# A change to a kernel

A Trainium2 kernel in raw Bass. Each change is traced through the code before it is run; then its result is given, and at the end why.

## The inputs

From the reference program:

~~~python
D_MODEL = 1024
BATCH = 1
SEQ = 1024
DEPTH = 1
D_FF = 2816
RMS_EPS = 1e-6
SUBLN_EPS = 1e-5
CONV_WIDTH = 4
DN_HEADS = 8
DN_HEAD_DIM = 64
DN_WIDTH = DN_HEADS * DN_HEAD_DIM
DN_CHUNK = 64
DIFF_HEADS = 4
DIFF_HEAD_DIM = 64
DIFF_V_DIM = 2 * DIFF_HEAD_DIM
DIFF_QK_WIDTH = DIFF_HEADS * 2 * DIFF_HEAD_DIM
DIFF_V_WIDTH = DIFF_HEADS * DIFF_V_DIM
Q_BLOCK = 128
N_BRANCHES = 2
IN_SPLIT_SIZES = (3 * DN_WIDTH, DN_WIDTH, DN_HEADS, DN_HEADS, DIFF_QK_WIDTH, DIFF_QK_WIDTH, DIFF_V_WIDTH, N_BRANCHES * D_MODEL)
W_IN_COLS = sum(IN_SPLIT_SIZES)
kernel_name = "hybrid_gdn_diffattn_macaron"
~~~

The reference program's inputs, by name, type and shape:

~~~text
x: float32 [1, 1024, 1024]
ffn1_norm: float32 [1, 1024]
ffn1_w_gate: float32 [1, 1024, 2816]
ffn1_w_up: float32 [1, 1024, 2816]
ffn1_w_down: float32 [1, 2816, 1024]
mix_norm: float32 [1, 1024]
w_in: float32 [1, 1024, 5648]
conv_qkv: float32 [1, 4, 1536]
dn_a_log: float32 [1, 8]
dn_dt_bias: float32 [1, 8]
dn_out_norm: float32 [1, 64]
diff_lambda_q1: float32 [1, 64]
diff_lambda_k1: float32 [1, 64]
diff_lambda_q2: float32 [1, 64]
diff_lambda_k2: float32 [1, 64]
diff_subln: float32 [1, 128]
w_branch_a: float32 [1, 512, 1024]
w_branch_b: float32 [1, 512, 1024]
w_out: float32 [1, 1024, 1024]
ffn2_norm: float32 [1, 1024]
ffn2_w_gate: float32 [1, 1024, 2816]
ffn2_w_up: float32 [1, 1024, 2816]
ffn2_w_down: float32 [1, 2816, 1024]
final_norm: float32 [1024]
~~~

## The kernel

This version passes the check below. Parts that the changes do not touch are left out, as marked.

~~~python
from contextlib import ExitStack
import concourse.bass as bass
from concourse import mybir
F32 = mybir.dt.float32
F32R = mybir.dt.float32r
ACT = mybir.ActivationFunctionType
ALU = mybir.AluOpType
AX_X = mybir.AxisListType.X
P = 128
D_MODEL = 1024
T = 1024
DC = D_MODEL // P
HALF = 512
NH = T // HALF
D_FF = 2816
FC = D_FF // P
HD = 64
DN_HEADS = 8
HP = DN_HEADS // 2
DN_W = DN_HEADS * HD
CH = 64
NCH = T // CH
DF_HEADS = 4
CONV = 4
# ... lines 25 to 28 left out
OFF_Z = 3 * DN_W
OFF_AB = OFF_Z + DN_W
# ... lines 31 to 35 left out
BETA_ROW = 32
# ... lines 37 to 39 left out
        self.ctx = ctx
        self.n = 0
        self.sems = []
    def sb(self, ctx, name, shape, dt=F32):
        self.n += 1
        return ctx.enter_context(self.nc.sbuf_tensor(f"{name}_{self.n}", shape, dt))
# ... lines 46 to 55 left out
    def sem(self, name):
        self.n += 1
        self.sems.append(self.nc.alloc_semaphore(name=f"{name}_{self.n}"))
        return self.sems[-1]
# ... lines 60 to 63 left out
def three_pass(pe, banks, w_hi, w_lo, x_hi, x_lo, start, stop):
    for h, bank in enumerate(banks):
        pe.matmul(bank, w_hi, x_hi[:, h * HALF:(h + 1) * HALF], start=start, stop=False)
    for h, bank in enumerate(banks):
        pe.matmul(bank, w_hi, x_lo[:, h * HALF:(h + 1) * HALF], start=False, stop=False)
    for h, bank in enumerate(banks):
        last = pe.matmul(bank, w_lo, x_hi[:, h * HALF:(h + 1) * HALF], start=False, stop=stop)
    return last
class Ring:
    def __init__(self, core, ctx, depth):
        self.depth = depth
        self.raw = core.sb(ctx, "w_raw", [P, depth, DC, P])
        self.hi = core.sb(ctx, "w_hi", [P, depth, DC, P], F32R)
        self.lo = core.sb(ctx, "w_lo", [P, depth, DC, P], F32R)
        self.landed = [core.sem(f"w_landed{s}") for s in range(depth)]
        self.hi_made = core.sem("w_hi_made")
        self.lo_made = core.sem("w_lo_made")
def setup_phase(core, a):
# ... lines 82 to 85 left out
    c.n_hi = c.sb(per, "n_hi", [P, DC, T], F32R)
    c.n_lo, c.n_raw = c.sb_shared(per, "n_lo", [P, DC, T])
# ... lines 88 to 98 left out
    with ExitStack() as ctx:
# ... lines 100 to 106 left out
        def _(sp):
# ... lines 108 to 112 left out
            for t in range(T // P):
                if t >= 2:
                    sp.wait_ge(turned, 2 * (t - 1))
                sp.dma_start(xin[:, t % 2, :], xrows[t]).then_inc(slot_in[t % 2], 16)
            sp.wait_ge(gains_in, 64)
# ... lines 118 to 161 left out
class Norm:
    def __init__(self, core, which, rstd, ss, split=True):
        self.core, self.gain, self.rstd, self.ss, self.split = core, core.gains[:, which, :], rstd, ss, split
# ... lines 165 to 171 left out
        self.lo_made = [core.sem("n_lo_even_made"), core.sem("n_lo_odd_made")]
# ... lines 173 to 175 left out
    def root(self, act):
        act.wait_ge(self.summed, 1)
        act.activation(self.rstd[:], self.ss.rearrange("p h t -> p (h t)"), ACT.Sqrt, scale=1.0 / D_MODEL,
                       bias=self.core.eps[:, 0:1]).then_inc(self.rooted, 1)
    def hi_parts(self, act):
        for k in range(DC):
            act.wait_ge(self.scaled, k + 1)
            act.activation(self.core.n_hi[:, k, :], self.core.n_raw[:, k, :], ACT.Copy).then_inc(self.hi_made, 1)
    def pairs(self, dve):
        for k in range(0, DC, 2):
            dve.wait_ge(self.squared, k + 2)
            x = self.core.n_raw[:, k, :]
            dve.tensor_tensor(x, x, self.core.n_raw[:, k + 1, :], ALU.add).then_inc(self.paired, 1)
# ... lines 189 to 195 left out
    def scale(self, dve):
# ... lines 197 to 200 left out
        for k in range(DC):
            dve.scalar_tensor_tensor(out=c.n_raw[:, k, :], in0=c.xT[:, k, :], scalar=self.gain[:, k:k + 1],
                                     in1=self.rstd[:], op0=ALU.mult, op1=ALU.mult).then_inc(self.scaled, 1)
            if self.split and k % 2:
                self.lo_part(dve, k - 1)
    def lo_part(self, engine, k):
        c = self.core
        engine.wait_ge(self.hi_made, k + 1)
        engine.tensor_tensor(c.n_lo[:, k, :], c.n_raw[:, k, :], c.n_hi[:, k, :].bitcast(F32),
                             ALU.subtract).then_inc(self.lo_made[k % 2], 1)
# ... lines 211 to 213 left out
    def wait_chunk(self, pe, k):
        pe.wait_ge(self.lo_made[k % 2], k // 2 + 1)
def output_phase(core, which, out):
# ... lines 217 to 220 left out
    with ExitStack() as ctx:
# ... lines 222 to 226 left out
        norm = Norm(c, which, rstd, ss[:], split=False)
# ... lines 228 to 230 left out
        def _(act):
            norm.squares(act)
            norm.root(act)
            for t in range(T // P):
# ... lines 235 to 238 left out
                act.activation(y[:, t % 2, HALF:], yps[:, k % 4, :], ACT.Copy).then_inc(copied_act, 1)
        @block.tensor
        def _(pe):
            norm.sums(pe)
            pe.wait_ge(norm.scaled, DC)
# ... lines 244 to 262 left out
        def _(sp):
            for t in range(T // P):
                sp.wait_ge(copied, t + 1)
                sp.wait_ge(copied_act, t + 1)
                sp.dma_start(orow[t], y[:, t % 2, :]).then_inc(slot_out[t % 2], 16)
            sp.wait_ge(slot_out[0], 16 * (T // P // 2))
            sp.wait_ge(slot_out[1], 16 * (T // P // 2))
def ffn_phase(core, which, w_gate, w_up, w_down):
    nc, c = core.nc, core
    PAIRS = FC // 2
    with ExitStack() as ctx:
        ring = Ring(c, ctx, 3)
# ... lines 275 to 288 left out
        norm = Norm(c, which, sg, ps_u[:])
# ... lines 290 to 293 left out
        slot = lambda k: (k - 2) % 3
# ... lines 295 to 297 left out
        def _(sp):
            def load(i, k, src, first=False):
                if not first:
                    sp.wait_ge(ring.lo_made, tile(i, k) - 2)
                sp.dma_start(ring.raw[:, slot(k)], src).then_inc(ring.landed[slot(k)], 16)
# ... lines 303 to 319 left out
        def _(act):
            def hi(i, k, first=False):
                act.wait_ge(ring.landed[slot(k)], 16 * (rnd(i, k) + 1))
# ... lines 323 to 326 left out
                act.activation(ring.hi[:, slot(k)], ring.raw[:, slot(k)], ACT.Copy).then_inc(ring.hi_made, 1)
# ... lines 328 to 332 left out
            def h_split(i, j):
                act.wait_ge(h_made, 2 * i + j + 1)
                act.activation(h_hi[:, j, :], h_raw[:, j, :], ACT.Copy).then_inc(h_hi_made, 1)
# ... lines 336 to 363 left out
        def _(dve):
            def lo(i, k):
                dve.wait_ge(ring.hi_made, tile(i, k) + 1)
                dve.tensor_tensor(ring.lo[:, slot(k)], ring.raw[:, slot(k)], ring.hi[:, slot(k)].bitcast(F32),
                                  ALU.subtract).then_inc(ring.lo_made, 1)
            def gated(i, j):
                dve.wait_ge(silu_done, 2 * i + j + 1)
                dve.wait_ge(product_done, 4 * i + 2 * j + 2)
                dve.tensor_tensor(h_raw[:, j, :], sg[:], ps_u[:].rearrange("p h t -> p (h t)"),
                                  ALU.mult).then_inc(h_made, 1)
            def h_rest(i, j):
                dve.wait_ge(h_hi_made, 2 * i + j + 1)
                dve.tensor_tensor(h_lo[:, j, :], h_raw[:, j, :], h_hi[:, j, :].bitcast(F32),
                                  ALU.subtract).then_inc(h_lo_made, 1)
            def add_down(i):
                for d in range(DC):
                    dve.wait_ge(down_done, DC * i + d + 1)
                    dve.scalar_tensor_tensor(out=c.xT[:, d, :], in0=ps_d[:, d % 2].rearrange("p h t -> p (h t)"),
                                             scalar=0.5, in1=c.xT[:, d, :], op0=ALU.mult,
                                             op1=ALU.add).then_inc(added, 1)
# ... lines 384 to 411 left out
        def _(pe):
            def gate(i, k, j, first=False):
                if not first:
                    pe.wait_ge(silu_done, 2 * i + j)
                pe.wait_ge(ring.lo_made, tile(i, k) + 1)
                for d in range(DC):
                    if first:
                        norm.wait_chunk(pe, d)
# ... lines 420 to 422 left out
            def up(i, k, j, first=False):
                if not first:
                    pe.wait_ge(h_made, 2 * i + j)
                pe.wait_ge(ring.lo_made, tile(i, k) + 1)
# ... lines 427 to 430 left out
            def down(i, ki, k, first=False):
                pe.wait_ge(ring.lo_made, tile(ki, k + 1) + 1)
# ... lines 433 to 458 left out
def past(engine, sem, value):
    if not (isinstance(value, int) and value <= 0):
        engine.wait_ge(sem, value)
# ... lines 462 to 464 left out
def mixer_setup(core, a, ctx):
    nc, c, per = core.nc, core, core.ctx
    c.masks = c.sb(per, "masks", [P, 7, CH])
    c.sel = c.sb(per, "sel", [BETA_ROW + 2 * DN_HEADS, HP, P])
    c.conv_w = c.sb(per, "conv_w", [P, 3, HP, CONV])
    c.branch_gain = c.sb(per, "branch_gain", [P, 2])
    c.dt_bias = c.sb(per, "dt_bias", [2 * DN_HEADS, 1])
    c.neg_a = c.sb(per, "neg_a", [2 * DN_HEADS, 1])
# ... lines 473 to 480 left out
    cut = c.sem("masks_cut")
# ... lines 482 to 484 left out
    def scalar_part(act):
        for kind in range(3):
            for hp in range(HP):
# ... lines 488 to 498 left out
        act.dma_start(c.dt_bias[0:DN_HEADS, :], a["dn_dt_bias"].rearrange("l h -> h l"),
                     allow_slow_non_contiguous=True).then_inc(loaded, 16)
        act.dma_start(c.neg_a[0:DN_HEADS, :], a["dn_a_log"].rearrange("l h -> h l"),
                     allow_slow_non_contiguous=True).then_inc(loaded, 16)
        act.wait_ge(step, 3)
        act.activation(lam_sum[:, 0:2], lam_sum[:, 0:2], ACT.Exp).then_inc(exped, 1)
        act.wait_ge(loaded, 16 * N_LOADS)
        act.activation(c.neg_a[:], c.neg_a[:], ACT.Exp).then_inc(exped, 1)
    N_LOADS = 3 * HP + 3 + 4 + 2
    def gpsimd_part(pool):
        made = [0]
        def select(view, op, fill, base, pattern, mult):
            pool.wait_ge(cut, made[0])
            pool.affine_select(out=view, in_=view, compare_op=op, fill=fill, base=base, pattern=pattern,
                               channel_multiplier=mult).then_inc(cut, 1)
            made[0] += 1
        pool.memset(wide[:], 1.0).then_inc(cut, 1)
        pool.memset(c.sel[:], 0.0).then_inc(cut, 1)
# ... lines 517 to 524 left out
        view = wide[:, 6, :].rearrange("p (b r) -> p b r", r=CH)
        select(view, ALU.is_ge, 0.0, 0, [[-CH, 2], [0, CH]], 1)
        select(view, ALU.is_ge, 0.0, 0, [[CH, 2], [1, CH]], -1)
        for kind in range(2):
            view = c.sel[BETA_ROW * kind:BETA_ROW * kind + 2 * DN_HEADS].rearrange("r h (b q) -> r h b q", b=2)
            select(view, ALU.not_equal, 1.0, -DN_HEADS * kind, [[-2, HP], [-1, 2], [0, CH]], 1)
    N_CUT = 2 + 18 + 2 + 2
    def clear_part(dve):
        dve.memset(c.dt_bias[:], 0.0).then_inc(cleared, 1)
        dve.memset(c.neg_a[:], 0.0).then_inc(cleared, 1)
# ... lines 535 to 537 left out
    def vector_part(dve):
        dve.wait_ge(loaded, 16 * N_LOADS)
        dve.tensor_scalar(c.branch_gain[:, 1:2], c.branch_gain[:, 1:2], 1.0 - LAM_INIT, None, ALU.mult)
        for m in range(2):
            dve.tensor_tensor(lam_in[:, m, :], lam_in[:, 2 * m, :], lam_in[:, 2 * m + 1, :],
                              ALU.mult).then_inc(step, 1)
            dve.wait_ge(step, m + 1)
        dve.tensor_reduce(lam_sum[:, 0:2], lam_in[:, 0:2, :], AX_X, ALU.add).then_inc(step, 1)
        dve.wait_ge(exped, 1)
        dve.tensor_tensor(lam_sum[:, 2:3], lam_sum[:, 1:2], lam_sum[:, 0:1], ALU.subtract).then_inc(step, 1)
        dve.wait_ge(step, 4)
        dve.tensor_scalar(lam_sum[:, 3:4], lam_sum[:, 2:3], -LAM_INIT, None, ALU.add).then_inc(step, 1)
        dve.wait_ge(lam_ready, 1)
        dve.tensor_copy(c.neg_lam[:], lam_ps[:, 0:1])
        dve.wait_ge(cut, N_CUT)
        dve.tensor_tensor(c.masks[:], wide[:, :, 0:CH], wide[:, :, CH:P], ALU.add)
        dve.wait_ge(exped, 2)
        dve.tensor_scalar(c.neg_a[:], c.neg_a[:], -1.0, None, ALU.mult)
    def tensor_part(pe):
        pe.wait_ge(step, 5)
        pe.matmul(lam_ps[:, 0:1], c.ones[0:1, :], lam_sum[:, 3:4], start=True, stop=True).then_inc(lam_ready, 1)
    return {"clear": clear_part, "gpsimd": gpsimd_part, "vector": vector_part, "scalar": scalar_part,
# ... lines 560 to 569 stand in the diff
def dn_project_phase(core, a, qkv, gc, beta):
    nc, c = core.nc, core
    with ExitStack() as ctx:
        ring = Ring(c, ctx, 3)
        pad = c.sb(ctx, "padded", [P, CONV - 1 + T])
        acc = c.sb(ctx, "conv_acc", [P, T])
        sq = c.sb(ctx, "squares", [P, T])
        root = c.sb(ctx, "root", [P, T])
        ps_x = c.ps(ctx, "ps_proj", [P, 3, NH, HALF])
        ps_s = c.ps(ctx, "ps_sum", [P, NH, HALF])
        projected = c.sem("projected")
        padded = c.sem("padded")
        pad_zero = c.sem("pad_zero")
        conv_step = c.sem("conv_step")
        silu_done = c.sem("silu_done")
        squared = c.sem("squared")
        head_summed = c.sem("head_summed")
        rooted = c.sem("rooted")
        inverted = c.sem("inverted")
# ... lines 589 to 612 stand in the diff
        @block.scalar
        def _(act):
            def hi(i, kind):
                act.wait_ge(ring.landed[kind], 16 * i + 16)
                past(act, projected, 3 * i + kind - 2)
                act.activation(ring.hi[:, kind], ring.raw[:, kind], ACT.Copy).then_inc(ring.hi_made, 1)
            def root_of(i, kind):
                act.wait_ge(head_summed, 2 * i + kind + 1)
                past(act, normed, 2 * i + kind)
                act.activation(root[:], flat(ps_s[:]), ACT.Sqrt, bias=c.eps[:, 0:1]).then_inc(rooted, 1)
            def pair(i, last=False):
                for kind in range(3):
                    if not (last and kind == 2):
                        hi(i + (kind + 2) // 3, (kind + 2) % 3)
                    act.wait_ge(projected, 3 * i + kind + 1)
                    past(act, conv_step, 4 * (3 * i + kind))
                    act.activation(pad[:, CONV - 1:], flat(ps_x[:, kind]), ACT.Copy).then_inc(padded, 1)
                    if kind:
                        root_of(i, kind - 1)
                    wait_apart(act, conv_step, 4 * (3 * i + kind) + 4)
                    act.activation(qkv[kind][:, i, :], acc[:], ACT.Silu).then_inc(silu_done, 1)
                    if kind < 2:
                        past(act, head_summed, 2 * i + kind)
# ... lines 636 to 661 stand in the diff
                dve.wait_ge(ring.hi_made, 3 * i + kind + 1)
                dve.tensor_tensor(ring.lo[:, kind], ring.raw[:, kind], ring.hi[:, kind].bitcast(F32),
                                  ALU.subtract).then_inc(ring.lo_made, 1)
            def normalise(i, kind):
                m = 2 * i + kind
                dve.wait_ge(rooted, m + 1)
                dve.reciprocal(root[:], root[:]).then_inc(inverted, 1)
                dve.wait_ge(inverted, m + 1)
                x = qkv[kind][:, i, :]
                dve.scalar_tensor_tensor(out=x, in0=x, scalar=(HD ** -0.5 if kind == 0 else 1.0), in1=root[:],
                                         op0=ALU.mult, op1=ALU.mult).then_inc(normed, 1)
            def pair(i, last=False):
                for kind in range(3):
                    if not (last and kind == 2):
                        lo(i + (kind + 2) // 3, (kind + 2) % 3)
                    s0 = 4 * (3 * i + kind)
                    w = lambda tap: c.conv_w[:, kind, i, tap:tap + 1]
                    dve.wait_ge(padded, 3 * i + kind + 1)
                    past(dve, silu_done, 3 * i + kind)
                    dve.tensor_scalar(acc[:], pad[:, CONV - 1:], w(CONV - 1), None, ALU.mult).then_inc(conv_step, 1)
                    for tap in range(CONV - 1):
                        dve.wait_ge(conv_step, s0 + tap + 1)
                        dve.scalar_tensor_tensor(out=acc[:], in0=pad[:, tap:tap + T], scalar=w(tap), in1=acc[:],
                                                 op0=ALU.mult, op1=ALU.add).then_inc(conv_step, 1)
                    if kind:
                        normalise(i, kind - 1)
# ... lines 688 to 718 stand in the diff
                for h in range(NH):
                    last = pe.matmul(ps_s[:, h], c.head_ones[:], sq[:, h * HALF:(h + 1) * HALF], start=True, stop=True)
                last.then_inc(head_summed, 1)
            def pair(i):
                tile(i, 0)
                tile(i, 1)
                head_sum(i, 0)
# ... lines 726 to 735 stand in the diff
    R = 2 * DN_HEADS
    C2 = 2
    UN = C2 * HP
    STEPS = NCH // C2
    SM = [P, UN, CH]
    with ExitStack() as ctx:
        sb = lambda name, shape=SM: c.sb(ctx, name, shape)
        kc, qc, vc = sb("kc"), sb("qc"), sb("vc")
        rows = sb("gc_beta_chunk", [BETA_ROW + R, C2 * CH])
        gcc, bcc = rows[0:R, :], rows[BETA_ROW:, :]
        diag = sb("diag", [P, 2, UN, CH])
        col = sb("col", [P, 2, UN])
        expo = sb("expo", [P, 3, UN])
        kb, rel, at, attT = sb("kb"), sb("rel"), sb("at"), sb("attT")
        qd = sb("qd")
        lev = sb("lev", [P, 6, UN, CH])
# ... lines 752 to 754 left out
        vnew, o_nat = sb("vnew", [P, HP, CH]), sb("o_nat")
        S = sb("state", [P, 2, HP, CH])
        psA, psB, psC, psD, psE, psF, psG, psH = (
            c.ps(ctx, f"ps_{n}", SM) for n in ("gc", "k_nat", "v_nat", "att", "AT", "beta", "g", "h"))
        psM, psU, psW = (psE, psH), (psF, psA), (psG, psD)
        s = {n: c.sem(n) for n in (
            "cut", "bcast", "nat", "kb_made", "scored", "decayed", "small_exp", "U_made", "lev_made",
# ... lines 762 to 765 left out
        bc = lambda x: x.unsqueeze(2).broadcast_to([P, x.shape[1], CH])
        over = lambda m: m.unsqueeze(1).broadcast_to([P, UN, CH])
        pair_of = lambda x, m: x[:, :, bass.ts(m, C2 * CH)].rearrange("p h (c s) -> p c h s", c=C2)
        units = lambda x: x[:].rearrange("p (c h) s -> p c h s", c=C2)
        of_chunk = lambda x, i: x[:, i * HP:(i + 1) * HP]
# ... lines 771 to 774 left out
        def _(pool):
            def step(m):
                past(pool, s["scored"], m)
                past(pool, s["q_made"], m)
                sl = bass.ts(m, C2 * CH)
                for i, (dst, src) in enumerate(((gcc, gc[:, sl]), (bcc, beta[:, sl]), (units(kc), pair_of(kT, m)),
                                                (units(qc), pair_of(qT, m)), (units(vc), pair_of(vT, m)))):
                    if i < 3:
                        past(pool, s["cut"], 5 * m + i)
                    pool.tensor_copy(dst, src).then_inc(s["cut"], 1)
# ... lines 785 to 788 left out
        def _(pe):
            def stacked(out, lhs, rhs, start=True, stop=True):
                for h in range(2):
                    r = slice(h * CH, (h + 1) * CH)
                    last = pe.matmul(out[r], lhs[r], rhs[r], start=start, stop=stop)
                return last
            def each(out, lhs, rhs):
                for u in range(out.shape[1]):
                    last = stacked(out[:, u], lhs[:, u], rhs if rhs is c.ident2 else rhs[:, u])
                return last
            def step(m):
                pe.wait_ge(s["cut"], 5 * m + 2)
                past(pe, s["S_made"], C2 * m + 1 if not isinstance(m, int) else 0)
                for kind, row in ((0, gcc), (1, bcc)):
                    pick = c.sel[BETA_ROW * kind:BETA_ROW * kind + R]
                    for u in range(UN):
                        i = u // HP
                        last = pe.matmul((psA, psF)[kind][:, u], pick[:, u % HP], row[:, i * CH:(i + 1) * CH],
                                         start=True, stop=True)
                last.then_inc(s["bcast"], 1)
                past(pe, s["oT_made"], m)
                wait_apart(pe, s["cut"], 5 * m + 5)
# ... lines 811 to 862 left out
        def _(act):
            def step(m):
                act.wait_ge(s["dve"], DV * m + DV_REL)
                act.activation(expo[:], expo[:], ACT.Exp).then_inc(s["small_exp"], 1)
                act.activation(rel[:], rel[:], ACT.Exp).then_inc(s["decayed"], 1)
                act.activation(qd[:], psA[:], ACT.Exp).then_inc(s["small_exp"], 1)
                act.wait_ge(s["W_ps"], m + 1)
                act.activation(W[:], psA[:], ACT.Copy).then_inc(s["W_made"], 1)
                for lv in range(1, LV + 1):
                    for i in range(C2):
                        act.wait_ge(s["M_ps"], C2 * (LV * m + lv - 1) + i + 1)
                        act.activation(of_chunk(M, i), of_chunk(psM[i], i), ACT.Copy).then_inc(s["M_made"], 1)
                for i in range(C2):
                    act.wait_ge(s["wt_ps"], C2 * m + i + 1)
                    act.activation(of_chunk(wtn, i), of_chunk(psM[i], i), ACT.Copy, scale=-1.0).then_inc(s["wt_made"], 1)
                for i in range(C2):
                    act.wait_ge(s["vnew_ps"], C2 * m + i + 1)
                    past(act, s["o_ps"], C2 * m + i)
                    act.activation(vnew[:], of_chunk(psW[i], i), ACT.Copy).then_inc(s["vnew_made"], 1)
                    act.wait_ge(s["o_ps"], C2 * m + i + 1)
                    act.activation(of_chunk(o_nat, i), of_chunk(psU[i], i), ACT.Copy).then_inc(s["o_made"], 1)
# ... lines 884 to 887 left out
        def _(dve):
            def step(m):
# ... lines 890 to 896 left out
                dve.wait_ge(s["cut"], 5 * m + 5)
                dve.tensor_tensor(diag[:, 0], psA[:], over(c.ident2[:]), ALU.mult)
                ordered(dve.tensor_tensor(diag[:, 1], psF[:], over(c.ident2[:]), ALU.mult))
                dve.tensor_tensor(kb[:], kc[:], psF[:], ALU.mult).then_inc(s["kb_made"], 1)
# ... lines 901 to 916 left out
                ordered(dve.tensor_tensor(lev[:, 0], at[:], over(c.masks[:, 0]), ALU.mult))
                own(10)
                dve.tensor_tensor(U[:], over(c.ident2[:]), lev[:, 0], ALU.subtract).then_inc(s["U_made"], 1)
                for lv in range(1, LV + 1):
                    last = dve.tensor_tensor(lev[:, lv], at[:], over(c.masks[:, lv]), ALU.mult)
                last.then_inc(s["lev_made"], 1)
                def rest():
                    ordered(dve.tensor_tensor(attT[:], psD[:], rel[:], ALU.mult))
                    dve.wait_ge(s["small_exp"], 2 * m + 2)
                    ordered(dve.tensor_tensor(bsc[:], col[:, 1], expo[:, 0, :], ALU.mult))
                    dve.tensor_tensor(qd[:], qc[:], qd[:], ALU.mult).then_inc(s["q_made"], 1)
                    yield
                    ordered(dve.tensor_tensor(kd[:], psB[:], bc(expo[:, 1, :]), ALU.mult))
                    ordered(dve.tensor_tensor(vb[:], psC[:], bc(col[:, 1]), ALU.mult))
                    yield
                    own(12)
                    dve.tensor_tensor(kbe[:], psB[:], bc(bsc[:]), ALU.mult).then_inc(s["kbe_made"], 1)
                    yield
                gaps = rest()
                for lv in range(1, LV + 1):
                    if lv <= 3:
                        next(gaps)
                    for i in range(C2):
                        dve.wait_ge(s["step_ps"], C2 * (LV * m + lv - 1) + i + 1)
                        if lv < LV:
                            dve.tensor_tensor(of_chunk(W, i), of_chunk(W, i), of_chunk(psW[i], i), ALU.subtract)
                        dve.tensor_tensor(of_chunk(U, i), of_chunk(U, i), of_chunk(psU[i], i),
                                          ALU.subtract).then_inc(taken[i], 1)
                for i in range(C2):
                    k = C2 * m + i
                    fade = bc(expo[:, 2, i * HP:(i + 1) * HP])
                    after = S[:, 1 - i]
                    past(dve, s["o_ps"], k)
                    dve.wait_ge(s["S_made"], k + 1)
                    dve.tensor_tensor(after, S[:, i], fade, ALU.mult).then_inc(s["S_faded"], 1)
                    dve.wait_ge(s["S_faded"], k + 1)
                    dve.wait_ge(s["dS_ps"], k + 1)
                    dve.tensor_tensor(after, after, of_chunk(psB, i), ALU.add).then_inc(s["S_made"], 1)
# ... lines 955 to 961 left out
def attention_phase(core, a, obT):
# ... lines 963 to 965 left out
    V, Q, K = range(3)
    NT = 3 * DF_HEADS
# ... lines 968 to 972 left out
    with ExitStack() as ctx:
        ring = Ring(c, ctx, 2)
        q, k = c.sb(ctx, "q", [P, 2, T]), c.sb(ctx, "k", [P, 2, T])
        v = c.sb(ctx, "v", [P, 2, NQ, P])
        bias = c.sb(ctx, "bias", [P, T])
# ... lines 978 to 985 left out
        s = {n: c.sem(n) for n in (
            "bias", "projected", "evacuated", "scored", "biased", "maxed", "negated", "exped", "combining",
            "combined", "turned", "taken", "o_ps", "o_made")}
        block = ctx.enter_context(nc.Block())
        kinds = [column_tiles(a["w_in"], off, DF_HEADS) for off in (OFF_V, OFF_Q, OFF_K)]
        flat = lambda x: x.rearrange("p h t -> p (h t)")
# ... lines 992 to 1005 left out
        @block.sync
        def _(sp):
            for t in range(NT):
                past(sp, ring.lo_made, t - 1)
                sp.dma_start(ring.raw[:, t % 2], kinds[t % 3][t // 3]).then_inc(ring.landed[t % 2], 16)
        @block.gpsimd
        def _(pool):
            pool.iota(bias[:], pattern=[[1, T]], base=-(T - P), channel_multiplier=-1,
                      allow_small_or_imprecise_dtypes=True).then_inc(s["bias"], 1)
            pool.wait_ge(s["bias"], 1)
            pool.affine_select(out=bias[:], in_=bias[:], compare_op=ALU.is_ge, fill=NEG, base=T - P,
                               pattern=[[-1, T]], channel_multiplier=1).then_inc(s["bias"], 1)
# ... lines 1018 to 1023 stand in the diff
                for d in range(d0, d1):
                    last = three_pass(pe, [ps_p[:, 0], ps_p[:, 1]], ring.hi[:, t % 2, d], ring.lo[:, t % 2, d],
                                      c.n_hi[:, d], c.n_lo[:, d], d == 0, d == DC - 1)
                if d1 == DC:
                    last.then_inc(s["projected"], 1)
            def turn(number, src, pieces):
                past(pe, s["taken"], number)
                for j in range(pieces):
                    last = pe.transpose(ps_t[:, j], src[:, j * P:(j + 1) * P], c.ident[:])
                last.then_inc(s["turned"], 1)
            def turn_v(h):
                pe.wait_ge(s["evacuated"], 3 * h + V + 1)
                for g in range(2):
                    turn(fill["v", h, g], q[:, h % 2, g * HALF:(g + 1) * HALF], 4)
            def scores(b):
                h, i, n = b // NQ, b % NQ, keys(b)
                pe.wait_ge(s["evacuated"], 3 * h + K + 1)
                past(pe, s["biased"], 2 * b)
                for m in range(2):
                    r = slice(m * HD, (m + 1) * HD)
                    for g in range((n + HALF - 1) // HALF):
                        w = min(HALF, n - g * HALF)
                        last = pe.matmul(ps_s[:, m, g, 0:w], q[r, h % 2, i * P:(i + 1) * P],
                                         k[r, h % 2, g * HALF:g * HALF + w], start=True, stop=True)
                last.then_inc(s["scored"], 1)
            projection(V, 0, DC)
# ... lines 1050 to 1073 stand in the diff
                    last = pe.matmul(ps_o[:, 0:P], v[:, h % 2, kb], pT[:, kb], start=(kb == 0), stop=(kb == i))
                last.then_inc(s["o_ps"], 1)
                if i == 3 and h + 1 < DF_HEADS:
                    turn_v(h + 1)
        @block.scalar
        def _(act):
            def hi(t):
                if t < NT:
                    act.wait_ge(ring.landed[t % 2], 16 * (t // 2) + 16)
                    past(act, s["projected"], t - 1)
                    act.activation(ring.hi[:, t % 2], ring.raw[:, t % 2], ACT.Copy).then_inc(ring.hi_made, 1)
            def evacuate(t):
                h, kind = t // 3, t % 3
                act.wait_ge(s["projected"], t + 1)
                past(act, s["scored"], NQ * (h - 1))
                if kind == Q:
                    act.wait_ge(s["turned"], fill["v", h, 1] + 1)
                act.activation((q, q, k)[kind][:, h % 2], flat(ps_p[:]), ACT.Copy,
                               scale=HD ** -0.5 if kind == Q else 1.0).then_inc(s["evacuated"], 1)
            def exps(b):
                act.wait_ge(s["negated"], b + 1)
                for m in range(2):
                    x = sc[:, b % 2, m, 0:keys(b)]
                    act.activation(x, x, ACT.Exp, bias=neg_max[:, b % 2, m:m + 1],
                                   accum_out=total[:, b % 2, m:m + 1]).then_inc(s["exped"], 1)
            def take_out(b):
                h, i = b // NQ, b % NQ
                act.wait_ge(s["o_ps"], b + 1)
                act.activation(obT[:, h, i * P:(i + 1) * P], ps_o[:, 0:P], ACT.Copy).then_inc(s["o_made"], 1)
# ... lines 1103 to 1108 left out
            for b in range(NB):
# ... lines 1110 to 1117 left out
                for g in range(groups(b)):
                    w = min(4, i + 1 - 4 * g)
                    act.wait_ge(s["turned"], fill[b, g] + 1)
                    past(act, s["o_ps"], b)
                    act.activation(pT[:, 4 * g:4 * g + w], ps_t[:, 0:w], ACT.Copy).then_inc(s["taken"], 1)
# ... lines 1123 to 1128 left out
        def _(dve):
            def lo(t):
                if t < NT:
                    dve.wait_ge(ring.hi_made, t + 1)
                    dve.tensor_tensor(ring.lo[:, t % 2], ring.raw[:, t % 2], ring.hi[:, t % 2].bitcast(F32),
                                      ALU.subtract).then_inc(ring.lo_made, 1)
            def take_v(h):
                past(dve, s["o_ps"], NQ * (h - 1))
# ... lines 1137 to 1139 left out
            def bias_and_max(b):
# ... lines 1141 to 1144 left out
                for m in range(2):
                    dve.scalar_tensor_tensor(out=sc[:, b % 2, m, 0:n], in0=bias[:, T - n:T],
                                             scalar=c.slopes[:, h:h + 1], in1=flat(ps_s[:, m])[:, 0:n],
                                             op0=ALU.mult, op1=ALU.add).then_inc(s["biased"], 1)
# ... lines 1149 to 1151 left out
                dve.tensor_scalar(neg_max[:, b % 2], neg_max[:, b % 2], -1.0, None, ALU.mult).then_inc(s["negated"], 1)
            def combine(b):
# ... lines 1154 to 1158 left out
                dve.tensor_scalar(p2, p2, w[:, 1:2], c.neg_lam[:], ALU.mult, ALU.mult).then_inc(s["combining"], 1)
                dve.wait_ge(s["combining"], 2 * b + 2)
                dve.scalar_tensor_tensor(out=p1, in0=p1, scalar=w[:, 0:1], in1=p2, op0=ALU.mult,
                                         op1=ALU.add).then_inc(s["combined"], 1)
            dve.wait_ge(s["bias"], 2)
# ... lines 1164 to 1178 left out
def branch_norm_phase(core, a, raw, lo_parts, hi_parts):
    nc, c = core.nc, core
    NR = DN_HEADS + DF_HEADS
    NJ = 2 * HP
    steps = [(j // 2, 1 - j % 2) for j in range(NJ)]
    with ExitStack() as ctx:
        ring = Ring(c, ctx, 2)
        sq = c.sb(ctx, "squares", [P, 2, T])
# ... lines 1187 to 1197 left out
        flat = lambda x: x.rearrange("p h t -> p (h t)")
        z_tiles = column_tiles(a["w_in"], OFF_Z, HP)
        @block.sync
        def _(sp):
            for t in range(HP):
                past(sp, ring.lo_made, t - 1)
                sp.dma_start(ring.raw[:, t % 2], z_tiles[t]).then_inc(ring.landed[t % 2], 16)
        @block.tensor
        def _(pe):
            def z(t):
                pe.wait_ge(ring.lo_made, t + 1)
                past(pe, s["value"], 2 * t)
                project(pe, c, ring, t % 2, [ps_z[:, 0], ps_z[:, 1]]).then_inc(s["z_ps"], 1)
# ... lines 1211 to 1235 left out
        def _(act):
            def hi(t):
                act.wait_ge(ring.landed[t % 2], 16 * (t // 2) + 16)
                past(act, s["z_ps"], t - 1)
                act.activation(ring.hi[:, t % 2], ring.raw[:, t % 2], ACT.Copy).then_inc(ring.hi_made, 1)
            for j, (t, b) in enumerate(steps):
                past(act, s["summed"], j - 1)
                act.activation(sq[:, j % 2], raw[b][:, t, :], ACT.Square).then_inc(s["squared"], 1)
# ... lines 1244 to 1247 left out
            for j, (t, b) in enumerate(steps):
                if b == 0:
                    act.wait_ge(s["z_ps"], t + 1)
                    act.activation(flat(ps_z[:]), flat(ps_z[:]), ACT.Silu).then_inc(s["z_gate"], 1)
# ... lines 1252 to 1254 left out
                act.activation(hi_parts[b][:, t, :], val[:, j % 2], ACT.Copy).then_inc(s["hi"], 1)
        @block.vector
        def _(dve):
            def lo(t):
                dve.wait_ge(ring.hi_made, t + 1)
                dve.tensor_tensor(ring.lo[:, t % 2], ring.raw[:, t % 2], ring.hi[:, t % 2].bitcast(F32),
                                  ALU.subtract).then_inc(ring.lo_made, 1)
# ... lines 1262 to 1265 left out
            dve.memset(size[0:DN_HEADS], 1.0 / HD).then_inc(s["cleared"], 1)
            dve.memset(eps[0:DN_HEADS], RMS_EPS).then_inc(s["cleared"], 1)
            for t in range(HP):
# ... lines 1269 to 1271 left out
                dve.memset(collect[:, 2 * t, DN_HEADS + t:DN_HEADS + t + 1], 1.0).then_inc(s["collect"], 1)
            dve.wait_ge(s["collect_turned"], 1)
            dve.tensor_copy(spread[:].rearrange("r j p -> r (j p)"), flat(ps_b[:, 0])[0:NR]).then_inc(s["spread_made"], 1)
# ... lines 1275 to 1278 left out
            dve.tensor_scalar(rstd[:], flat(ps_s[:]), size[:], eps[:], ALU.mult, ALU.add).then_inc(s["mean"], 1)
            dve.wait_ge(s["rooted"], 1)
            dve.reciprocal(rstd[:], rstd[:]).then_inc(s["inverted"], 1)
            def split(j):
                t, b = steps[j]
                dve.wait_ge(s["hi"], j + 1)
                dve.tensor_tensor(lo_parts[b][:, t, :], val[:, j % 2], hi_parts[b][:, t, :].bitcast(F32),
                                  ALU.subtract).then_inc(s["lo"], 1)
            for j, (t, b) in enumerate(steps):
# ... lines 1288 to 1290 left out
                normed = dve.scalar_tensor_tensor(out=out, in0=raw[b][:, t, :], scalar=c.branch_gain[:, b:b + 1],
                                                  in1=flat(ps_b[:, j % 2]), op0=ALU.mult, op1=ALU.mult)
                if b:
                    normed.then_inc(s["value"], 1)
                else:
                    normed.then_inc(s["ungated"], 1)
# ... lines 1297 to 1299 left out
                    dve.tensor_tensor(out, out, flat(ps_z[:]), ALU.mult).then_inc(s["value"], 1)
# ... lines 1301 to 1303 left out
def merge_phase(core, a, o_hi, o_lo):
    nc, c = core.nc, core
    with ExitStack() as ctx:
        ring = Ring(c, ctx, 2)
# ... lines 1308 to 1313 left out
        s = {n: c.sem(n) for n in ("branches", "gates", "sig", "mul", "m_hi", "m_lo", "out_ps", "added")}
        block = ctx.enter_context(nc.Block())
        flat = lambda x: x.rearrange("p h t -> p (h t)")
        gates_a = column_tiles(a["w_in"], OFF_G, DC)
        gates_b = column_tiles(a["w_in"], OFF_G + D_MODEL, DC)
# ... lines 1319 to 1321 left out
        BR, OUT, GA, GB = range(4)
        NO = DC * NH
        def number(d, kind):
# ... lines 1325 to 1332 left out
        def _(sp):
            def load(d, kind, src):
                slot, _ = place(d, kind)
                past(sp, ring.lo_made, number(d, kind) - 1)
                if kind == BR:
                    for b in range(2):
                        sp.dma_start(ring.raw[:, slot, b * KB:(b + 1) * KB], br[b][d]).then_inc(ring.landed[slot], 16)
                else:
                    sp.dma_start(ring.raw[:, slot], src).then_inc(ring.landed[slot], 16)
# ... lines 1342 to 1349 left out
            sp.wait_ge(ring.lo_made, 4 * DC - 2)
            sp.dma_start(ring.raw[:, 1], w_out[DC - 1]).then_inc(ring.landed[1], 16)
        @block.scalar
        def _(act):
            def split(slot, landed):
                act.wait_ge(ring.landed[slot], landed)
                act.activation(ring.hi[:, slot], ring.raw[:, slot], ACT.Copy).then_inc(ring.hi_made, 1)
            def hi(d, kind):
                if kind == BR:
                    past(act, s["gates"], 2 * d - 1)
                elif kind == OUT:
                    act.wait_ge(s["gates"], 2 * d)
                elif kind == GA:
                    past(act, s["branches"], d + 1 if not (isinstance(d, int) and d == 0) else 0)
                elif isinstance(d, int) and d == 0:
# ... lines 1365 to 1368 left out
            def gate(d, b, dst):
                act.wait_ge(s["gates"], 2 * d + b + 1)
                past(act, s["m_lo"], d)
                act.activation(dst[:], flat(ps_w[:, b]), ACT.Sigmoid).then_inc(s["sig"], 1)
            def merged(d):
                act.wait_ge(s["mul"], 3 * d + 3)
                past(act, s["out_ps"], NO * d)
                act.activation(m_hi[:], ga[:], ACT.Copy).then_inc(s["m_hi"], 1)
# ... lines 1377 to 1400 left out
        def _(dve):
            def lo(t, slot):
                dve.wait_ge(ring.hi_made, t + 1)
                dve.tensor_tensor(ring.lo[:, slot], ring.raw[:, slot], ring.hi[:, slot].bitcast(F32),
                                  ALU.subtract).then_inc(ring.lo_made, 1)
            def gated(d, b, dst):
                dve.wait_ge(s["sig"], 2 * d + b + 1)
                dve.tensor_tensor(dst[:], dst[:], flat(ps_y[:, b]), ALU.mult).then_inc(s["mul"], 1)
            def merged(d):
                dve.wait_ge(s["mul"], 3 * d + 2)
                dve.tensor_tensor(ga[:], ga[:], gb[:], ALU.add).then_inc(s["mul"], 1)
            def merged_lo(d):
                dve.wait_ge(s["m_hi"], d + 1)
                dve.tensor_tensor(m_lo[:], ga[:], m_hi[:].bitcast(F32), ALU.subtract).then_inc(s["m_lo"], 1)
            def add_out(d, first, end):
                for e in range(first, end):
                    for h in range(NH):
                        dve.wait_ge(s["out_ps"], NO * d + NH * e + h + 1)
                        x = c.xT[:, e, h * HALF:(h + 1) * HALF]
                        dve.tensor_tensor(x, x, ps_w[:, e % 2, h], ALU.add).then_inc(s["added"], 1)
# ... lines 1421 to 1424 left out
            lo(number(1, BR), 1)
            gated(0, 1, gb)
            merged(0)
            lo(number(1, OUT), 0)
# ... lines 1429 to 1435 left out
                lo(4 * d + 3, 1)
                gated(d, 1, gb)
                merged(d)
                if not last:
                    lo(4 * d + 4, 0)
                merged_lo(d)
            with dve.Fori(1, DC - 1) as d:
                chunk(d)
            chunk(DC - 1, True)
            add_out(DC - 1, 0, DC)
        @block.tensor
        def _(pe):
# ... lines 1448 to 1455 stand in the diff
                                          k == 0, k == KB - 1)
                last.then_inc(s["branches"], 1)
            def gate(d, b):
                slot, _ = place(d, (GA, GB)[b])
                pe.wait_ge(ring.lo_made, number(d, (GA, GB)[b]) + 1)
                past(pe, s["added"], NO * d - 2 * (1 - b))
                project(pe, c, ring, slot, [ps_w[:, b, 0], ps_w[:, b, 1]]).then_inc(s["gates"], 1)
            def out(d, t, slot):
                pe.wait_ge(ring.lo_made, t + 1)
                pe.wait_ge(s["m_lo"], d + 1)
                for e in range(DC):
                    for h in range(NH):
# ... lines 1468 to 1470 left out
                        pe.matmul(bank, ring.hi[:, slot, e], m_hi[:, hs], start=True, stop=False)
                        pe.matmul(bank, ring.hi[:, slot, e], m_lo[:, hs], start=False, stop=False)
                        pe.matmul(bank, ring.lo[:, slot, e], m_hi[:, hs], start=False,
# ... lines 1474 to 1487 left out
def mixer(core, a):
    nc, c = core.nc, core
    with ExitStack() as ctx:
        SH = [P, HP, T]
        q_hi, qT = c.sb_shared(ctx, "oa", SH)
        with ExitStack() as dn:
            kT, vT = c.sb(dn, "kT", SH), c.sb(dn, "vT", SH)
            gc_beta = c.sb(dn, "gc_beta", [BETA_ROW + 2 * DN_HEADS, T])
            gc, beta = gc_beta[0:2 * DN_HEADS, :], gc_beta[BETA_ROW:, :]
            dn_project_phase(c, a, [qT, kT, vT], gc, beta)
            core.end_phase()
            dn_phase(c, [qT, kT, vT], gc, beta)
# ... lines 1500 to 1510 left out
        core = Core(nc, ctx)
# ... lines 1512 to 1520 left out
_INS = ["x", "ffn1_norm", "ffn1_w_gate", "ffn1_w_up", "ffn1_w_down", "mix_norm", "w_in", "conv_qkv",
# ... lines 1522 to 1539 left out
~~~

## The check

Each version is built for the chip and then run in the instruction-level simulator with its race detector on. The run must end, and the outputs must be finite and agree with the reference within bounds. A version can fail by a data race, a semaphore race, a deadlock, NaN or inf, wrong values, a read of memory that it has not written, or a refusal by the build. The simulator fills memory that was never written with NaN and refuses most reads of bytes that still belong to an earlier tile.

## Change 1, to the kernel above

~~~diff
--- before.py
+++ after.py
@@ -560,10 +560,8 @@
             "tensor": tensor_part}
 def column_tiles(w, first, count):
     return w[0, :, first:first + count * P].rearrange("(k p) (f c) -> f p k c", p=P, c=P)
-def project(pe, core, ring, slot, banks, norm=None):
+def project(pe, core, ring, slot, banks):
     for d in range(DC):
-        if norm is not None:
-            norm.wait_chunk(pe, d)
         last = three_pass(pe, banks, ring.hi[:, slot, d], ring.lo[:, slot, d], core.n_hi[:, d], core.n_lo[:, d],
                           d == 0, d == DC - 1)
     return last
@@ -589,24 +587,32 @@
         normed = c.sem("normed")
         gate_step = c.sem("decay_step")
         gate_act = c.sem("decay_act")
+        R = 2 * DN_HEADS
+        ab_raw = c.sb(ctx, "ab_raw", [P, DC, R])
+        ab_hi, ab_lo = c.sb(ctx, "ab_hi", [P, DC, R], F32R), c.sb(ctx, "ab_lo", [P, DC, R], F32R)
+        ab_landed = c.sem("ab_landed")
+        ab_hi_made = c.sem("ab_hi_made")
+        ab_lo_made = c.sem("ab_lo_made")
+        ab_projected = c.sem("ab_projected")
+        z_rows, abs_rows, exp_rows, decay_rows = (x[0:R, i, :] for x, i in (
+            (qkv[0], HP - 1), (qkv[1], HP - 1), (qkv[2], HP - 1), (qkv[2], HP - 2)))
         norm = Norm(c, 1, root, ps_s[:])
         block = ctx.enter_context(nc.Block())
         w_in = a["w_in"]
         kinds = [column_tiles(w_in, kind * DN_W, HP) for kind in range(3)]
-        NT = 3 * HP
         flat = lambda x: x.rearrange("p h t -> p (h t)")
         @block.sync
         def _(sp):
             def load(i, kind):
                 past(sp, ring.lo_made, 3 * i + kind - 2)
                 sp.dma_start(ring.raw[:, kind], kinds[kind][i]).then_inc(ring.landed[kind], 16)
+            sp.dma_start(ab_raw[:], w_in[0, :, OFF_AB:OFF_AB + R].rearrange("(k p) c -> p k c", p=P)).then_inc(
+                ab_landed, 16)
             for kind in range(3):
                 load(0, kind)
             with sp.Fori(1, HP) as i:
                 for kind in range(3):
                     load(i, kind)
-            sp.wait_ge(ring.lo_made, NT - 2)
-            sp.dma_start(ring.raw[:, 0], column_tiles(w_in, OFF_AB, 1)[0]).then_inc(ring.landed[0], 16)
         @block.gpsimd
         def _(pool):
             norm.odd_lo_parts(pool)
@@ -636,26 +642,26 @@
                         wait_apart(act, silu_done, 3 * i + kind + 1)
                         act.activation(sq[:], qkv[kind][:, i, :], ACT.Square).then_inc(squared, 1)
             norm.squares(act)
+            act.wait_ge(ab_landed, 16)
+            act.activation(ab_hi[:], ab_raw[:], ACT.Copy).then_inc(ab_hi_made, 1)
             hi(0, 0)
             norm.root(act)
             hi(0, 1)
             norm.hi_parts(act)
+            ab = flat(ps_x[0:R, 2])
+            act.wait_ge(ab_projected, 1)
+            act.activation(z_rows, ab, ACT.Identity, bias=c.dt_bias[:]).then_inc(gate_act, 1)
+            act.activation(beta, ab, ACT.Sigmoid).then_inc(gate_act, 1)
+            act.wait_ge(gate_act, 1)
+            act.activation(abs_rows, z_rows, ACT.Abs).then_inc(gate_act, 1)
+            act.wait_ge(gate_act, 3)
+            act.activation(exp_rows, abs_rows, ACT.Exp, scale=-1.0).then_inc(gate_act, 1)
+            act.wait_ge(gate_act, 4)
+            act.activation(decay_rows, exp_rows, ACT.Ln, bias=1.0).then_inc(gate_act, 1)
             pair(0)
             with act.Fori(1, HP - 1) as i:
                 pair(i)
             pair(HP - 1, True)
-            R = 2 * DN_HEADS
-            ab = flat(ps_x[0:R, 0])
-            act.wait_ge(projected, NT + 1)
-            act.wait_ge(normed, 2 * HP)
-            act.activation(pad[0:R, 0:T], ab, ACT.Identity, bias=c.dt_bias[:]).then_inc(gate_act, 1)
-            act.activation(beta, ab, ACT.Sigmoid).then_inc(gate_act, 1)
-            act.wait_ge(gate_act, 1)
-            act.activation(acc[0:R, :], pad[0:R, 0:T], ACT.Abs).then_inc(gate_act, 1)
-            act.wait_ge(gate_act, 3)
-            act.activation(sq[0:R, :], acc[0:R, :], ACT.Exp, scale=-1.0).then_inc(gate_act, 1)
-            act.wait_ge(gate_act, 4)
-            act.activation(root[0:R, :], sq[0:R, :], ACT.Ln, bias=1.0).then_inc(gate_act, 1)
         @block.vector
         def _(dve):
             def lo(i, kind):
@@ -688,31 +694,32 @@
             dve.memset(pad[:, 0:CONV - 1], 0.0).then_inc(pad_zero, 1)
             dve.wait_ge(pad_zero, 1)
             norm.pairs(dve)
+            dve.wait_ge(ab_hi_made, 1)
+            dve.tensor_tensor(ab_lo[:], ab_raw[:], ab_hi[:].bitcast(F32), ALU.subtract).then_inc(ab_lo_made, 1)
             lo(0, 0)
             norm.scale(dve)
             lo(0, 1)
+            dve.wait_ge(gate_act, 5)
+            dve.scalar_tensor_tensor(out=decay_rows, in0=z_rows, scalar=0.0, in1=decay_rows, op0=ALU.max,
+                                     op1=ALU.add).then_inc(gate_step, 1)
+            dve.memset(abs_rows, 1.0).then_inc(gate_step, 1)
+            dve.wait_ge(gate_step, 2)
+            dve.memset(abs_rows.rearrange("r (n s) -> r n s", s=CH)[:, :, 0:1], 0.0).then_inc(gate_step, 1)
+            dve.tensor_scalar(decay_rows, decay_rows, c.neg_a[:], None, ALU.mult).then_inc(gate_step, 1)
+            dve.wait_ge(gate_step, 4)
+            dve.tensor_tensor_scan(gc, abs_rows, decay_rows, 0.0, ALU.mult, ALU.add).then_inc(gate_step, 1)
             pair(0)
             with dve.Fori(1, HP - 1) as i:
                 pair(i)
             pair(HP - 1, True)
-            R = 2 * DN_HEADS
-            dve.wait_ge(gate_act, 5)
-            dve.scalar_tensor_tensor(out=root[0:R, :], in0=pad[0:R, 0:T], scalar=0.0, in1=root[0:R, :], op0=ALU.max,
-                                     op1=ALU.add).then_inc(gate_step, 1)
-            dve.memset(acc[0:R, :], 1.0).then_inc(gate_step, 1)
-            dve.wait_ge(gate_step, 2)
-            dve.memset(acc[0:R, :].rearrange("r (n s) -> r n s", s=CH)[:, :, 0:1], 0.0).then_inc(gate_step, 1)
-            dve.tensor_scalar(root[0:R, :], root[0:R, :], c.neg_a[:], None, ALU.mult).then_inc(gate_step, 1)
-            dve.wait_ge(gate_step, 4)
-            dve.tensor_tensor_scan(gc, acc[0:R, :], root[0:R, :], 0.0, ALU.mult, ALU.add)
         @block.tensor
         def _(pe):
             def tile(i, kind):
                 pe.wait_ge(ring.lo_made, 3 * i + kind + 1)
                 past(pe, padded, 3 * i + kind - 2)
-                first = isinstance(i, int) and i + kind == 0
-                project(pe, c, ring, kind, [ps_x[:, kind, 0], ps_x[:, kind, 1]],
-                        norm if first else None).then_inc(projected, 1)
+                if isinstance(i, int) and i == 0 and kind == 2:
+                    pe.wait_ge(gate_act, 2)
+                project(pe, c, ring, kind, [ps_x[:, kind, 0], ps_x[:, kind, 1]]).then_inc(projected, 1)
             def head_sum(i, kind):
                 pe.wait_ge(squared, 2 * i + kind + 1)
                 past(pe, rooted, 2 * i + kind)
@@ -726,10 +733,15 @@
                 tile(i, 2)
                 head_sum(i, 1)
             norm.sums(pe)
+            pe.wait_ge(ab_lo_made, 1)
+            for d in range(DC):
+                norm.wait_chunk(pe, d)
+                last = three_pass(pe, [ps_x[0:R, 2, 0], ps_x[0:R, 2, 1]], ab_hi[:, d], ab_lo[:, d], c.n_hi[:, d],
+                                  c.n_lo[:, d], d == 0, d == DC - 1)
+            last.then_inc(ab_projected, 1)
             pair(0)
             with pe.Fori(1, HP) as i:
                 pair(i)
-            tile(HP, 0)
 def dn_phase(core, qkv, gc, beta):
     nc, c = core.nc, core
     qT, kT, vT = qkv
@@ -1018,6 +1030,8 @@
         @block.tensor
         def _(pe):
             def projection(t, d0, d1):
+                if d0 == d1:
+                    return
                 if d0 == 0:
                     pe.wait_ge(ring.lo_made, t + 1)
                     past(pe, s["evacuated"], t)
@@ -1050,24 +1064,31 @@
             projection(Q, 0, 1)
             turn_v(0)
             projection(Q, 1, DC)
-            def part_of_projections(number):
+            def part_of_projections(number, last):
                 h, part = number // NQ + 1, number % NQ
                 if h < DF_HEADS:
                     kind, steps = SPREAD[part]
                     d0 = sum(n for kd, n in SPREAD[:part] if kd == kind)
-                    projection(3 * h + kind, d0, d0 + steps)
+                    end = d0 + steps
+                    cut = end if end == DC else end - 1
+                    if last:
+                        projection(3 * h + kind, cut, end)
+                    else:
+                        projection(3 * h + kind, d0, cut)
             projection(K, 0, DC)
             scores(0)
-            part_of_projections(0)
+            part_of_projections(0, False)
+            part_of_projections(0, True)
             scores(1)
             for b in range(NB):
                 h, i = b // NQ, b % NQ
-                part_of_projections(b + 1)
+                part_of_projections(b + 1, False)
                 if b + 2 < NB:
                     scores(b + 2)
                 pe.wait_ge(s["combined"], b + 1)
                 for g in range(groups(b)):
                     turn(fill[b, g], sc[:, b % 2, 0, g * HALF:], min(4, i + 1 - 4 * g))
+                part_of_projections(b + 1, True)
                 pe.wait_ge(s["taken"], fill[b, groups(b) - 1] + 1)
                 past(pe, s["o_made"], b)
                 for kb in range(i + 1):
@@ -1448,8 +1469,8 @@
             def branches(d):
                 slot, _ = place(d, BR)
                 pe.wait_ge(ring.lo_made, number(d, BR) + 1)
-                past(pe, s["mul"], 3 * d)
                 for b in range(2):
+                    past(pe, s["mul"], 3 * d - 2 + b)
                     for k in range(KB):
                         last = three_pass(pe, [ps_y[:, b, 0], ps_y[:, b, 1]], ring.hi[:, slot, b * KB + k],
                                           ring.lo[:, slot, b * KB + k], o_hi[b][:, k], o_lo[b][:, k],
~~~

### Trace

1. The hunks in order.
- `project` loses its `norm` argument.
- Project phase, setup and sync: adds `ab_raw`, `ab_hi`, `ab_lo` `[P, 8, 16]`, four semaphores, and four scratch views in `qkv`. A 16-column load goes first. The tail load of the 128-column tile into `ring.raw[:, 0]` is removed.
- Scalar: adds the `ab_hi` split. The decay block moves from after `pair(HP - 1, True)` to before `pair(0)`.
- Vector: adds `ab_lo`. The decay arithmetic moves ahead of `pair(0)`, and the scan gains an increment.
- Tensor: adds a 16-row projection into `ps_x[0:R, 2]`. `tile(0, 2)` gains a wait on `gate_act`, and `tile(HP, 0)` is removed.
- Attention: an empty projection returns early, and each part is cut into a main piece and its final step.
- Merge: the wait in `branches` becomes one per `b`.

2. `project`. The norm waits now stand in the ab loop, `norm.wait_chunk(pe, d)` for d = 0..7, ahead of `pair(0)` on the same engine. Every later tile therefore comes after all eight chunks were awaited. This closes.

3. Start of the phase: is there a cycle?
- ACT runs `norm.squares`, waits `ab_landed` 16, makes `ab_hi`, then hi(0,0), `root`, hi(0,1), `hi_parts`, and waits `ab_projected`.
- DVE runs `pairs`, waits `ab_hi_made`, makes `ab_lo`, then lo(0,0), `scale`, lo(0,1), and waits `gate_act` 5.
- PE runs `norm.sums`, waits `ab_lo_made` 1, then the chunks. `root` needs only `sums`, which stands ahead of the ab wait on PE. `lo_part` needs `hi_parts`, which ACT issues before it waits for `ab_projected`. The opening has no cycle.

4. The new operands. `ab_raw` is filled by the load and read after `ab_landed` 16. `ab_hi` is read on DVE after `ab_hi_made`, and both parts on PE after `ab_lo_made` 1. The product has 16 output rows, 512 columns per bank, and uses one bank per half, within the PSUM page's limit. The first pass of d = 0 carries `start=True`, so the two banks are overwritten. The added SBUF is 3 × 8 × 16 × 4 = 1536 bytes per partition; the total cannot be formed from the printed lines.

5. Banks of `ps_x[.., 2]`. Could `tile(0, 2)` overwrite the ab sums while ACT reads them? The readers are the `Identity` and `Sigmoid` activations, which make `gate_act` 1 and 2; `pe.wait_ge(gate_act, 2)` precedes that tile's project. The later `Abs`, `Exp` and `Ln` read SBUF only. `tile(0, 0)` and `tile(0, 1)` use other banks. Closed by that wait.

6. Scratch rows in `qkv`. The bytes are `qkv[0][0:16, 3]`, `qkv[1][0:16, 3]`, `qkv[2][0:16, 3]` and `qkv[2][0:16, 2]`. Their final values are the Silu outputs of pair 3, and of pair 2 for kind 2. Could a Silu land while DVE still reads a scratch row? Each Silu first takes `wait_apart(act, conv_step, 4 * (3 * i + kind) + 4)`, and DVE increments `conv_step` only after the scan in its strict FIFO queue. `gate_act` counts 1 to 5 all come from ACT and `gate_step` counts 1 to 5 all from DVE, so neither has competing incrementers. On DVE, the memset of `abs_rows` follows `gate_act` 5, which is after `Exp` read it; the scan follows `gate_step` 4, after the strided zeros and the scaled decay rows. Closed.

7. The removed tail had partners: the load, `tile(HP, 0)`, and one split on ACT and one on DVE. Where did those splits stand? In ACT's `pair`, which no hunk edits:
`if not (last and kind == 2):` then `hi(i + (kind + 2) // 3, (kind + 2) % 3)`.
Trips by hand:
- pair(0): kind 0 gives hi(0, 2), kind 1 gives hi(1, 0), kind 2 gives hi(1, 1).
- pair(2): hi(2, 2), hi(3, 0), hi(3, 1).
- pair(3, True): kind 0 gives hi(3, 2); kind 1 gives 3 + 3 // 3 = 4 and 3 % 3 = 0, so hi(4, 0); kind 2 is skipped.
The guard drops only kind 2, so hi(4, 0) is still issued. That was the thirteenth tile, the old ab tile.

8. What does hi(4, 0) wait for? `act.wait_ge(ring.landed[kind], 16 * i + 16)` gives `landed[0]` ≥ 16 × 4 + 16 = 80. The increments of `landed[0]` come from `load(i, 0)`: one from `load(0, kind)`, and three from `sp.Fori(1, HP)` with i = 1, 2, 3. That makes 4 × 16 = 64. The old tail supplied the fifth, `.then_inc(ring.landed[0], 16)`, reaching 80, and the diff deletes it. The new ab load increments `ab_landed`, not `landed[0]`. The semaphore stops at 64.

9. Can the run pass around it? ACT's queue is in order, so it stops in pair(3), kind 1, before `act.activation(pad[:, CONV - 1:], flat(ps_x[:, kind]), ACT.Copy)`. `padded` then stays at 10 while DVE needs 3 × 3 + 1 + 1 = 11. DVE's own `pair` has the same guard and issues lo(4, 0), which waits `ring.hi_made` ≥ 13. Completed splits number 12, from tiles 0 to 11, so DVE stops there even sooner in its own sequence. PE ends at `head_sum(3, 0)`, which waits `squared` ≥ 7: the Square for kind 0 of pair 3 was issued before the stall, so this one is met. Its next waits in pair 3 include `head_sum(3, 1)` with `squared` ≥ 8, which is never reached. The phase cannot end.

10. The pair loop before that point. hi(1, 0) waits `landed[0]` ≥ 32 and `projected` ≥ 1; load(1, 0) waits `lo_made` ≥ 1. A middle trip, hi(3, 0) in pair(2), waits 64, which load(3, 0) supplies. All earlier trips balance, so the stall is first met in the last pair.

11. Attention. With `d0 == d1` the call returns before any wait. A piece ending at `DC` is not cut, so its `projected` increment keeps its place; a one-step piece at d0 = 0 leaves its opening waits to the `last=True` call, which runs them with the matmuls. The values of `SPREAD` are left out, but the split preserves the d order for each kind.

12. Merge. The `mul` order per d is gated 0, gated 1, merged. `ps_y[:, 0]` was last read by `gated(d-1, 0)`, count 3(d-1) + 1 = 3d - 2; `ps_y[:, 1]` by `gated(d-1, 1)`, count 3d - 1. The new waits are exactly these, and d = 0 gives -2 and -1, which `past` skips. Closed.

13. Weighing. The early projection, the scratch rows and the two later hunks hold on the printed lines. The stall in steps 7 to 9 depends on no timing: ACT requires 80 of a semaphore that only ever receives 64, and DVE requires a thirteenth split that cannot come. The forecast is a hang in the last pair of the projection phase.

Verdict before the run: it deadlocks (chance of passing: 3 in 100).

### Result

The version deadlocked.

~~~text
DeadlockException: Deadlock detected!
simulate(): machine quiescent with 6 timeline(s) still parked — deadlock:
  The program has branches, so an instruction said to be still to come may never run.
  Core 0: ACT is stuck at I-1959 (EventSemaphore, just before kernel.py:624): w_landed0_75 (Sem100) is 64 and must be >= 80. Everything found on this core that adds to it has run; SP I-1738 (DMACopy, kernel.py:608) is the last in program order.
  Core 0: DVE is stuck at I-2254 (TensorTensor, kernel.py:669): w_hi_made_78 (Sem103) is 12 and must be >= 13. ACT I-1960 (Activation, kernel.py:624) would add 1, but comes 1 instruction after I-1959, where ACT is stuck.
  Core 0: PL is stuck at I-2704 (EventSemaphore, just before kernel.py:61): barrier_Pool_Activation_PE_DVE_SP_gather (Sem96) is 1 and must be >= 4. SP I-2714 (Drain) would add 1, but comes 1 instruction after I-2702, where SP is stuck; 54 more instructions would add to it.
  Core 0: PE is stuck at I-2685 (EventSemaphore, just before kernel.py:727): squared_91 (Sem110) is 7 and must be >= 8. ACT I-1973 (Activation, kernel.py:643) would add 1, but comes 11 instructions after I-1959, where ACT is stuck.
  Core 0: SP is stuck at I-2702 (EventSemaphore): barrier_Pool_Activation_PE_DVE_SP_release (Sem97) is 0 and must be >= 1. PL I-2705 (EventSemaphore, just before kernel.py:61) would add 4, but comes 1 instruction after I-2704, where PL is stuck; 13 more instructions would add to it.
~~~

## Trying a fix

Steps 7 to 9 found it: ACT's `w_landed0` at 64 of 80 is hi(4, 0), DVE's `w_hi_made` at 12 of 13 is lo(4, 0), and PE's `squared` at 7 of 8 follows. Both `pair` guards must drop kind 1 too; restoring the load would restore the removed tile.

~~~diff
--- before.py
+++ after.py
@@ -629,5 +629,5 @@
             def pair(i, last=False):
                 for kind in range(3):
-                    if not (last and kind == 2):
+                    if not (last and kind):
                         hi(i + (kind + 2) // 3, (kind + 2) % 3)
                     act.wait_ge(projected, 3 * i + kind + 1)
@@ -679,5 +679,5 @@
             def pair(i, last=False):
                 for kind in range(3):
-                    if not (last and kind == 2):
+                    if not (last and kind):
                         lo(i + (kind + 2) // 3, (kind + 2) % 3)
                     s0 = 4 * (3 * i + kind)
~~~

In the last pair only kind 0 now splits a tile, hi(3, 2) and lo(3, 2), so loads, splits and projected tiles all end at twelve. No printed wait needs a thirteenth. The remaining risk lies behind the hang: the attention cuts and the merge waits have not run yet. Their counts agree in steps 11 and 12, though `SPREAD` is left out, so a pass is likely. Chance of passing: 88 in 100.

The patched version passed the check.

The pass confirms that trimming both guards ends the hang and that nothing behind it fails the check; the patched version was not run on a chip. The patch cures the fault: it drops splits of a tile that nothing loads or multiplies, and gives up no part of the change. The attention and merge hunks passed only along with the rest, so neither is proven alone.

## Why change 1 failed

A wait for at least a count can be met only if the increments issued add up to at least that count, which is arithmetic from the code. Before the change, the tail load and `tile(HP, 0)` made the last look-ahead tile real, so the same guards were right. A chip would hang too (not run): the Trainium skill's page on debugging hangs names unsatisfiable semaphore waits as a cause.

The trace in hindsight. Steps 7 and 8 decided it, and they hold.

Three statements are false. Step 1 says that each attention part is cut into a main piece and its final step; a part that ends at `DC` is not cut, as step 11 says. Step 6 calls the Silu outputs the final values of the scratch rows; for kinds 0 and 1 `normalise` later rewrites them in place. The Silu is still the first of pair 2's and pair 3's writes to those rows, so the closure of that step stands. Step 9 says "PE ends at `head_sum(3, 0)`"; PE passes it and stops at `head_sum(3, 1)`, as the same step goes on to say.

The patched version keeps the ab projection, the scratch rows, the attention split and the merge waits, so the closures of steps 3 to 6, 11 and 12 agree with its pass in the simulator. Step 6 leans on `wait_apart` and step 11 on `SPREAD`, whose definitions are left out.

To carry over. When a change alters the number of tiles in a software-pipelined ring, recount the look-ahead guards on every engine that splits or consumes tiles, and compare each final wait with the increments that remain for it.
